# A change to a kernel

A Trainium2 kernel in Tile for eight cores. Each change is traced through the code before it is run; then its result is given, and at the end why.

## The inputs

From the reference program:

~~~python
D_MODEL = 1024
BATCH = 1
SEQ = 1024
DEPTH = 1
DEC_BATCH = 1
DEC_SEQ = 2048
PAST_LEN = 128
FOURIER_GROUPS = 4
FOURIER_GROUP_DIM = 128
FOURIER_WIDTH = FOURIER_GROUPS * FOURIER_GROUP_DIM
N_HEADS = 8
N_KV_HEADS = 2
HEAD_DIM = 64
ATTN_WIDTH = N_HEADS * HEAD_DIM
KV_WIDTH = N_KV_HEADS * HEAD_DIM
WINDOW = 128
BLOCK = 128
N_BUCKETS = 32
MAX_DISTANCE = 128
MIX_WIDTH = FOURIER_WIDTH + ATTN_WIDTH
IN_WIDTH = FOURIER_WIDTH + ATTN_WIDTH + 2 * KV_WIDTH
N_EXPERTS = 16
CAPACITY_FACTOR = 2
D_EXPERT = 1024
EPS = 1e-6
kernel_name = "hybrid_fnet_swa_ec_encoder"
_drawn_inputs = setup_float32
def setup_float32(seed: int = 0) -> dict:
    key = jax.random.key(0)
    ks = jax.random.split(key, 16)
    f32 = jnp.float32
    nrm = lambda k, shape, scale: jax.random.normal(k, shape, f32) * scale
    return {
        "x_prompt": nrm(ks[0], (BATCH, SEQ, D_MODEL), 1.0),
        "x_sample": nrm(ks[1], (DEC_BATCH, DEC_SEQ, D_MODEL), 1.0),
        "w_in": nrm(ks[2], (DEPTH, D_MODEL, IN_WIDTH), D_MODEL ** -0.5),
        "w_fourier": nrm(ks[3], (DEPTH, FOURIER_GROUPS, FOURIER_GROUP_DIM, FOURIER_GROUP_DIM), FOURIER_GROUP_DIM ** -0.5),
        "attn_sink": nrm(ks[4], (DEPTH, N_HEADS), 0.5),
        "rel_bias": nrm(ks[5], (N_BUCKETS, N_HEADS), 0.1),
        "w_out": nrm(ks[6], (DEPTH, MIX_WIDTH, D_MODEL), MIX_WIDTH ** -0.5),
        "norm_mix": 1.0 + nrm(ks[7], (DEPTH, D_MODEL), 0.02),
        "norm_ffn": 1.0 + nrm(ks[8], (DEPTH, D_MODEL), 0.02),
        "w_router": nrm(ks[9], (DEPTH, D_MODEL, N_EXPERTS), D_MODEL ** -0.5),
        "w_gate": nrm(ks[10], (DEPTH, N_EXPERTS, D_MODEL, D_EXPERT), D_MODEL ** -0.5),
        "w_up": nrm(ks[11], (DEPTH, N_EXPERTS, D_MODEL, D_EXPERT), D_MODEL ** -0.5),
        "w_down": nrm(ks[12], (DEPTH, N_EXPERTS, D_EXPERT, D_MODEL), D_EXPERT ** -0.5),
        "norm_final": 1.0 + nrm(ks[13], (D_MODEL,), 0.02),
    }
def setup_float32(seed=0):
    import zlib
    import numpy as np
    out = dict(_drawn_inputs(seed))
    spreads = {}
    factors = {'attn_sink': 8.0,
     'rel_bias': 5.646,
     'norm_mix': 4.055,
     'norm_ffn': 3.86,
     'norm_final': 2.745}
    for name, (base, spread) in spreads.items():
        noise = np.random.default_rng([zlib.crc32(name.encode()), seed]).standard_normal(out[name].shape)
        drawn = base * np.exp(spread * noise) if base else spread * noise
        out[name] = __import__('jax').numpy.asarray(drawn.astype(out[name].dtype))
    for name, factor in factors.items():
        out[name] = (out[name] * factor).astype(out[name].dtype)
    return out
def setup_inputs():
    return {k: jnp.asarray(v).astype(jnp.bfloat16) for k, v in setup_float32(0).items()}
~~~

## The kernel

This version passes the check below. Parts that the changes do not touch are left out, as marked.

~~~python
import ml_dtypes
import numpy as np
import concourse.bass as bass
import concourse.libnrt as libnrt
from concourse import mybir
from concourse.libnrt import PhysicalAddress
from concourse.kernels.custom_comms.operand import get_peer_info
BF = mybir.dt.bfloat16
F16 = mybir.dt.float16
F32 = mybir.dt.float32
U32 = mybir.dt.uint32
AF = mybir.ActivationFunctionType
ALU = mybir.AluOpType
AX = mybir.AxisListType
EPS = 1e-6
NEG = -1e30
GROUPS = [list(range(8))]
KM = 15
NIT = 6
SLO = -101.0
SHI = 0.5
def input_shard_spec():
    e = (None, ("core_a", "core_b", "hbm"), None, None)
    return {"w_gate": e, "w_up": e, "w_down": e}
def t5_bucket(rel):
    ret = np.where(rel > 0, 16, 0)
    n = np.abs(rel)
    large = 8 + (np.log(np.maximum(n, 1).astype(np.float32) / np.float32(8)) / np.float32(np.log(16.0)) * np.float32(8)).astype(np.int32)
    large = np.minimum(large, 15)
    return ret + np.where(n < 8, n, large)
def make_consts():
    c = {}
# ... lines 33 to 38 left out
    for core in range(8):
# ... lines 40 to 47 left out
    R, q = p // 16, p % 16
# ... lines 49 to 60 left out
    oh = np.zeros((33, 512), np.float32)
    oh[t5_bucket(rel), np.arange(512)] = 1
# ... lines 63 to 69 left out
    c["iota"] = np.tile(np.arange(256), (128, 1)).astype(np.float16)
# ... lines 71 to 89 left out
    for it in range(NIT):
# ... lines 91 to 93 left out
def kernel(tc, ins, outs):
    nc = tc.nc
    C = make_consts()
    K = {n: nc.inline_tensor(a, name="cst_" + n) for n, a in C.items()}
    pid = nc.partition_id()
    xp, xs = ins["x_prompt"][0], ins["x_sample"][0]
    Hd = [nc.dram_tensor("h_p", [1024, 1024], F16), nc.dram_tensor("h_s", [2048, 1024], F16)]
    Pd = [[nc.dram_tensor("p_p", [1024, 1024], BF)],
          [nc.dram_tensor("p_s0", [2048, 512], BF), nc.dram_tensor("p_s1", [2048, 512], BF)]]
    bd = nc.dram_tensor("bias_d", [8, 512], BF)
# ... lines 104 to 107 left out
    pb = ctx.enter_context(tc.sbuf_pool(name="mid", bufs=1))
    wg0 = ctx.enter_context(tc.sbuf_pool(name="wg0", bufs=1))
    psp = ctx.enter_context(tc.psum_pool(name="ps", bufs=8))
    def ps(shape, dt=F32):
        return psp.tile(shape, dt, tag="bank", name="bank")
    alt = [0]
    def evac(out, in_, eng=None):
        alt[0] += 1
        e = eng or ("v" if alt[0] % 2 else "s")
        if e == "v":
            return nc.vector.tensor_copy(out, in_)
        return nc.scalar.copy(out, in_)
    pacm = tc.sbuf_pool(name="ph1", bufs=1)
    pa = pacm.__enter__()
    def cload(pool, name, shape, dt, src=None, eng=None):
        t = pool.tile(shape, dt, name="c_" + name)
        (eng or nc.sync).dma_start(out=t[:], in_=K[name][:, :] if src is None else src)
        return t
    XS = [pa.tile([128, 8, 128], BF, name="XSp"), pa.tile([128, 8, 256], BF, name="XSs")]
    XC = [pa.tile([128, 8, 384], BF, name="XCp"), pa.tile([128, 8, 512], BF, name="XCs")]
    WI = pa.tile([128, 8, 1280], BF, name="WI")
    WG = WI[:].bitcast(F16)
    wi = ins["w_in"][0].rearrange("(k p) n -> p k n", p=128)
    def tload(dst, src):
        nc.sync.dma_start_transpose(out=dst, in_=src)
# ... lines 133 to 136 left out
    RB = pa.tile([33, 8], BF, name="RB")
# ... lines 138 to 140 left out
    gm = pa.tile([128, 8], BF, name="gm")
# ... lines 142 to 146 left out
    WF = pa.tile([128, 4, 128], BF, name="WF")
    nc.scalar.dma_start(out=WF[:], in_=ins["w_fourier"][0].rearrange("g c d -> c g d"))
    TW = pa.tile([128, 3, 3, 128], F16, name="TW")
# ... lines 150 to 152 left out
    sink = cp.tile([128, 8], BF, name="sink")
# ... lines 154 to 159 left out
    WO = pb.tile([128, 8, 1024], BF, name="WO", tag="big")
    nc.sync.dma_start(out=WO[:], in_=ins["w_out"][0].rearrange("(k p) n -> p k n", p=128))
    XR = cp.tile([128, 3, 1024], BF, name="XR")
# ... lines 163 to 165 left out
    GF = cp.tile([128, 1024], BF, name="GF")
    nc.sync.dma_start(out=GF[:], in_=ins["norm_ffn"][:, :].to_broadcast([128, 1024]))
    WR = cp.tile([128, 8, 16], BF, name="WR")
    nc.sync.dma_start(out=WR[:], in_=ins["w_router"][0].rearrange("(k p) e -> p k e", p=128))
    pfx = cload(cp, "pfx", [128, 512], F16, eng=nc.sync)
    steps = cload(cp, "steps", [128, NIT * 2 * KM], F32, eng=nc.sync)
    iota = cload(cp, "iota", [128, 256], F16, eng=nc.sync)
    val = cload(cp, "val", [128, 2 * 24 * 4], F16, eng=nc.sync)
    scan = cload(cp, "scan", [128, 96], F32, eng=nc.sync)
    GL = cp.tile([128, 1024], BF, name="GL")
    nc.sync.dma_start(out=GL[:], in_=ins["norm_final"][:].unsqueeze(0).to_broadcast([128, 1024]))
    W = {}
    chain = []
    def bulk(out, in_):
        i = nc.sync.dma_start(out=out, in_=in_)
        if len(chain) >= 2:
            tc.add_manual_dep(i.ins, chain[-2].ins.name, mybir.DependencyInfo(mybir.DependencyClass.Sync, mybir.DependencyReason.DATA), reason="bulk loads in pairs")
        chain.append(i)
    def wload(pool, n, e):
        t = pool.tile([128, 8, 1024], BF, name=f"{n}{e}")
        src = ins["w_" + n][0, e].rearrange("(k p) n -> p k n", p=128)
        for c in range(0, 8, 2):
            bulk(t[:, c:c + 2, :], src[:, c:c + 2, :])
        W[n, e] = t
    wload(wg0, "gate", 0)
    Z = pa.tile([128, 512], BF, name="Z")
# ... lines 192 to 195 left out
    epst = cp.tile([128, 1], F32, name="epst")
    nc.vector.memset(epst[:], EPS)
    mhalf = cp.tile([128, 1], F32, name="mhalf")
    nc.vector.memset(mhalf[:], -0.5)
    onesb = pa.tile([128, 128], BF, name="onesb")
    nc.vector.memset(onesb[:], 1.0 / 1024)
    gmf = pa.tile([128, 8], F32, name="gmf")
    nc.vector.tensor_copy(gmf[:], gm[:])
    sinkf = cp.tile([128, 8], F32, name="sinkf")
    nc.vector.tensor_scalar(sinkf[:], sink[:], -1.0, None, ALU.mult)
    pt = ps([8, 512])
    nc.tensor.matmul(pt[:], lhsT=RB[:, :], rhs=oneh[:, :], start=True, stop=True)
    bsb = pa.tile([8, 512], BF, name="bsb")
    nc.vector.tensor_copy(bsb[:], pt[:])
    nc.gpsimd.dma_start(out=bd[:, :], in_=bsb[:])
    B1 = pb.tile([128, 8, 384], BF, name="B1", tag="g6", bufs=2)
    src = bd[:, :]
    BQ = pa.tile([128, 8, 384], BF, name="BQ", tag="SQ", bufs=2)
    nc.gpsimd.dma_start(out=BQ[:], in_=bass.AP(tensor=src.tensor, offset=src.offset, ap=[[1, 128], [512, 8], [1, 384]]))
    CW = pa.tile([128, 4, 256], F16, name="CW")
    RBC = {}
    RTC = {}
    def stats(nm, X, n, tok):
        pt = ps([128, n])
        nt = n // 128
        if tok:
            pt2 = ps([128, 2 * nt])
        for kh in range(2):
            SQ = pa.tile([128, 4, n], BF, name="SQ" + nm, tag="SQ", bufs=2)
# ... lines 225 to 232 left out
        r = pa.tile([128, n], F32, name="rb" + nm)
# ... lines 234 to 236 left out
        if tok:
            r = pa.tile([128, nt], F32, name="rt" + nm)
# ... lines 239 to 251 left out
        pt = ps([128, 512])
# ... lines 253 to 255 left out
        pt = ps([128, 384])
        nc.tensor.matmul(pt[:], lhsT=flip[:], rhs=BQ[:, h, :], start=True, stop=True)
        evac(B1[:, h, :], pt[:])
    Y = pb.tile([128, 3, 2, 512], F16, name="Y", tag="g6", bufs=2)
    def fourier(seq):
        n = 128 * (1 + seq)
        zfT = pa.tile([128, 4, n], F16, name=f"zfT{seq}")
# ... lines 263 to 267 left out
        for t in range(seq, 1 + 2 * seq):
            l = t - seq
            UV = pa.tile([128, 2, 4, 128], F16, name="UV", tag="UV", bufs=2)
# ... lines 271 to 287 left out
    def qkv(seq):
        nq, nk = (128, 384) if seq == 0 else (256, 512)
        X, rb, rt = XC[seq], RBC[f"c{seq}"], RTC[f"c{seq}"]
        qT[seq] = pb.tile([128, 4, nq], F16, name=f"qT{seq}", tag="g4", bufs=4)
        KV = pb.tile([128, 3, nk], F16, name=f"KV{seq}", tag="g4", bufs=4)
        kT[seq] = (KV[:, 0, :], KV[:, 2, :])
        V[seq] = KV[:, 1, :].rearrange("p (t d) -> p t d", d=128)
        pt = ps([128, nk])
# ... lines 296 to 310 left out
    A = [pb.tile([128, 1, 8, 64], F16, name="Ap"), pb.tile([128, 2, 8, 64], F16, name="As")]
    def attend(seq):
        heads = [(b, h) for b in range(1 + seq) for h in range(8)]
        st = {}
        blk = {}
        def score(i):
            b, h = heads[i]
            if h == 0:
                nm = cp.tile([128, 8], F32, name="nm", tag="nm", bufs=2)
                den = cp.tile([128, 8], F32, name="den", tag="den", bufs=2)
                blk[b] = (nm, den)
            nm, den = blk[b]
            m, par, s = h // 2, h % 2, h // 4
            rows = slice(64 * par, 64 * par + 64)
            ed = {(0, 0): [(0, 0), (1, 256)], (1, 0): [(2, 0)], (1, 1): [(3, 256)]}[seq, b]
            sp = ps([128, 384])
            nc.tensor.matmul(sp[:], lhsT=qT[seq][rows, m, b * 128:(b + 1) * 128], rhs=kT[seq][s ^ par][rows, b * 128:b * 128 + 384], start=True, stop=False)
            for j, (v, c) in enumerate(ed):
                nc.tensor.matmul(sp[:, c:c + 128], lhsT=ident[:], rhs=edge[:, v, :], start=False, stop=j == len(ed) - 1)
            tt = pb.tile([128, 384], F32, name="tt", tag="tt", bufs=3)
            nc.vector.tensor_tensor_reduce(tt[:], sp[:], B1[:, h, :], -1.0, sinkf[:, h:h + 1], ALU.add, ALU.min, accum_out=nm[:, h:h + 1])
            P = pb.tile([128, 384], F16, name="P", tag="P", bufs=4)
            nc.scalar.activation(P[:], tt[:], AF.Exp, bias=nm[:, h:h + 1], scale=-1.0, accum_out=den[:, h:h + 1])
            st[i] = P
        def trans(i):
            P = st.pop(i)
            tp = ps([128, 3, 128], F16)
            for j in range(3):
                nc.tensor.transpose(tp[:, j, :], P[:, j * 128:(j + 1) * 128], ident[:])
            PT = pb.tile([128, 3, 128], F16, name="PT", tag="PT", bufs=3)
            evac(PT[:], tp[:], "s" if i % 8 in (1, 4, 6) else "v")
            st[i, "t"] = PT
        def apply(i):
            b, h = heads[i]
            s = h // 4
            PT = st.pop((i, "t"))
            if h == 0:
                blk[b, "o"] = ps([128, 8, 64])
            op = blk[b, "o"]
            for j in range(3):
                nc.tensor.matmul(op[:, h, :], lhsT=PT[:, j, :], rhs=V[seq][:, b + j, s * 64:s * 64 + 64], start=j == 0, stop=j == 2)
            if h == 7:
                nm, den = blk[b]
                ex = cp.tile([128, 8], F32, name="ex", tag="ex", bufs=2)
                nc.vector.tensor_tensor(ex[:], nm[:], sinkf[:], ALU.subtract)
                nc.scalar.activation(ex[:], ex[:], AF.Exp)
                nc.vector.tensor_tensor(den[:], den[:], ex[:], ALU.add)
                nc.vector.reciprocal(den[:], den[:])
                nc.vector.tensor_tensor(A[seq][:, b], op[:], den[:].unsqueeze(2).to_broadcast([128, 8, 64]), ALU.mult)
        for i in range(len(heads) + 3):
            if 2 <= i < len(heads) + 2:
                trans(i - 2)
            if i >= 3:
                apply(i - 3)
            if i < len(heads):
                score(i)
            yield
    YR = {}
    AR = {}
    def send(seq):
        if seq == 0:
            YR[0] = pb.tile([128, 1024], F16, name="YRp")
            AR[0] = pb.tile([128, 512], F16, name="ARp")
        else:
            YR[1] = pb.tile([128, 2, 1024], F16, name="YRs", tag="g4", bufs=4)
            AR[1] = pb.tile([128, 1024], F16, name="ARs")
        with tc.collective(replica_groups=GROUPS, shared_outs=[YR[seq][:], AR[seq][:]], sems=2, stream=f"s{seq}") as cc:
            s0, s1 = cc.sems
            i0 = 0
            if seq == 0:
                i0 += cc.remote_dma_broadcast_einops(YR[0][:], Y[:, 0].rearrange("p r f -> p (r f)"), remote_sem=s0, rearrange="R (S q) f -> S (R q) f")
            else:
                for i in range(2):
                    i0 += cc.remote_dma_broadcast_einops(YR[1][64 * i:64 * i + 64], Y[:, 1 + i].rearrange("p r f -> p (r f)"), remote_sem=s0, rearrange="R (S G q) f -> S (R q) G f", sizes={"G": 2})
            i1 = cc.remote_dma_broadcast_einops(AR[seq][:], A[seq][:].rearrange("p t h d -> p (t h d)"), remote_sem=s1, rearrange="R (S q) f -> S (R q) f")
            cc.wait_inc(s0, i0, acquire=[YR[seq][:]])
            cc.wait_inc(s1, i1, acquire=[AR[seq][:]])
    X1 = cp.tile([128, 3, 1024], F32, name="X1")
    SL = cp.tile([128, 3, 2, 16], F32, name="SL")
    ssx = cp.tile([128, 3, 2], F32, name="ssx")
    RS = [cp.tile([128, 8, 2, 2], F32, name="RSp"), cp.tile([128, 8, 4, 2], F32, name="RSs")]
    H2 = {}
    def rstd_of(ss, out):
        nc.gpsimd.tensor_scalar(out, ss, 1.0 / 1024, EPS, ALU.mult, ALU.add)
        nc.gpsimd.tensor_tensor(out, out, mhalf[:], ALU.pow)
    def mid(seq):
        nt = 1 + seq
        N = 128 * nt
        MT = pb.tile([128, 8, N], F16, name="MT", tag="MT")
        for m in range(4):
            pt = ps([128, N])
            for G in range(nt):
                if seq == 0:
                    o = pt[:]
                    ys = [YR[0][:, r * 512 + m * 128:r * 512 + m * 128 + 128] for r in range(2)]
                    ds = [d2[:, r * 128:(r + 1) * 128] for r in range(2)]
                else:
                    o = pt[:].rearrange("p (x q) -> p x q", q=16)[:, :, 8 * G:8 * G + 8]
                    ys = [YR[1][:, G, r * 512 + m * 128:r * 512 + m * 128 + 128] for r in range(2)]
                    ds = [d2[:, 256 + r * 128:256 + (r + 1) * 128].rearrange("p (x q) -> p x q", q=8) for r in range(2)]
                for r in range(2):
                    nc.tensor.matmul(o, lhsT=ys[r], rhs=ds[r], start=r == 0, stop=r == 1)
            evac(MT[:, m, :], pt[:])
        yield
        for i in range(nt):
            t = seq + i
            pt = ps([128, 4, 128], F16)
            for k in range(4):
                nc.tensor.transpose(pt[:, k, :], AR[seq][:, i * 512 + k * 128:i * 512 + (k + 1) * 128], ident[:])
            evac(MT[:, 4:8, i * 128:(i + 1) * 128], pt[:])
        yield
        for i in range(nt):
            t = seq + i
            for n in range(2):
                pt = ps([128, 512])
                for k in range(8):
                    nc.tensor.matmul(pt[:], lhsT=MT[:, k, i * 128:(i + 1) * 128], rhs=WO[:, k, n * 512:(n + 1) * 512], start=k == 0, stop=k == 7)
                nc.vector.tensor_tensor(X1[:, t, n * 512:(n + 1) * 512], pt[:], XR[:, t, n * 512:(n + 1) * 512], ALU.add)
                junk = pb.tile([128, 512], BF, name="junk_s", tag="junk")
                nc.scalar.activation(junk[:], X1[:, t, n * 512:(n + 1) * 512], AF.Square, accum_out=ssx[:, t, n:n + 1])
                yield
        for i in range(nt):
            t = seq + i
            rs = cp.tile([128, 1], F32, name="rsx", tag="rsx", bufs=2)
            nc.vector.tensor_tensor(rs[:], ssx[:, t, 0:1], ssx[:, t, 1:2], ALU.add)
            nc.scalar.activation(rs[:], rs[:], AF.Ln, bias=epst[:], scale=1.0 / 1024)
            nc.scalar.activation(rs[:], rs[:], AF.Exp, scale=-0.5)
            yield
            H2[t] = cp.tile([128, 1024], F16, name="H2", tag="H2", bufs=2)
            nc.vector.scalar_tensor_tensor(H2[t][:], X1[:, t, :], rs[:], GF[:], ALU.mult, ALU.mult)
            yield
        hTs = []
        for i in range(nt):
            t = seq + i
            pt = ps([128, 8, 128], F16)
            for k in range(8):
                nc.tensor.transpose(pt[:, k, :], H2[t][:, k * 128:(k + 1) * 128], ident[:])
            hT = pb.tile([128, 8, 128], F16, name="h2T", tag="h2T", bufs=2)
            evac(hT[:, 0:4], pt[:, 0:4], "s")
            evac(hT[:, 4:8], pt[:, 4:8], "v")
            hTs.append(hT)
            yield
        shs = []
        for i in range(nt):
# ... lines 455 to 458 left out
            mx = cp.tile([128, 1], F32, name="lmx", tag="lmx", bufs=2)
            nc.vector.reduce_max(mx[:], lg[:], axis=AX.X)
            sh = cp.tile([128, 16], F32, name="lsh", tag="lsh", bufs=2)
            nc.vector.tensor_scalar(sh[:], lg[:], mx[:], None, ALU.subtract)
            e = cp.tile([128, 16], F32, name="lex", tag="lex", bufs=2)
            sm = cp.tile([128, 1], F32, name="lsm", tag="lsm", bufs=2)
            nc.scalar.activation(e[:], sh[:], AF.Exp, accum_out=sm[:])
            ls = cp.tile([128, 1], F32, name="lls", tag="lls", bufs=2)
            nc.scalar.activation(ls[:], sm[:], AF.Ln)
            shs.append((sh, e, sm, ls))
            yield
        for i in range(nt):
            t = seq + i
            sh, e, sm, ls = shs[i]
            nc.vector.reciprocal(sm[:], sm[:])
            nc.vector.tensor_scalar(SL[:, t, 1, :], e[:], sm[:], None, ALU.mult)
            nc.vector.tensor_scalar(SL[:, t, 0, :], sh[:], ls[:], -100.0, ALU.subtract, ALU.max)
        with tc.collective(replica_groups=GROUPS, shared_outs=[Hd[seq][:, :], RS[seq][:]], sems=2, stream=f"s{seq}") as cc:
            s0, s1 = cc.sems
            inc0 = cc.remote_dma_broadcast_einops(RS[seq][:], SL[:, seq:seq + nt].rearrange("p t v (S e) -> p (t v) S e", S=8), remote_sem=s0, rearrange="R p t S e -> S p R t e")
            inc1 = 0
            for i in range(nt):
                o = Hd[seq][:, :].rearrange("(r t p) f -> t r p f", r=8, t=nt)[i]
                inc1 += cc.remote_dma_broadcast_einops(o, H2[seq + i][:], remote_sem=s1, repeat="R p f -> S R p f")
            cc.wait_inc(s0, inc0, acquire=[RS[seq][:]])
            cc.wait_inc(s1, inc1, acquire=[Hd[seq][:, :]])
        yield
    GT, IX = {}, {}
    p3 = cp
    def topk(seq):
        nt = 1 + seq
        ncol = 8 * nt
        cap = 128 * nt
        n = f"{seq}"
        s = p3.tile([128, 2, ncol], F32, name="s" + n)
        nc.vector.tensor_copy(s[:].rearrange("p e (t r) -> p e t r", t=nt), RS[seq][:].rearrange("p r (t v) e -> p e t r v", v=2)[:, :, :, :, 0])
        lo = p3.tile([128, 2], F32, name="lo" + n)
        nc.vector.memset(lo[:], SLO)
        hi = p3.tile([128, 2], F32, name="hi" + n)
        for it in range(NIT):
            T = p3.tile([128, 2, KM], F32, name="T", tag="T", bufs=2)
            nc.vector.tensor_tensor(T[:], steps[:, it * 2 * KM:(it + 1) * 2 * KM].rearrange("p (e m) -> p e m", e=2), lo[:].unsqueeze(2).to_broadcast([128, 2, KM]), ALU.add)
            M = p3.tile([128, 2, KM, ncol], F16, name="M", tag="M", bufs=1)
            nc.vector.tensor_tensor(M[:], s[:].unsqueeze(2).to_broadcast([128, 2, KM, ncol]), T[:].unsqueeze(3).to_broadcast([128, 2, KM, ncol]), ALU.is_ge)
            yield
            pt = ps([128, 2 * KM, ncol])
            nc.tensor.matmul(pt[:].rearrange("p a b -> p (a b)"), lhsT=pfx[:, 384:512], rhs=M[:].rearrange("p e m c -> p (e m c)"), start=True, stop=True)
            cnt = p3.tile([128, 2, KM], F32, name="cnt", tag="cnt", bufs=2)
            nc.vector.tensor_reduce(cnt[:].rearrange("p e m -> p (e m)"), pt[:], axis=AX.X, op=ALU.add)
            nc.vector.tensor_scalar(cnt[:], cnt[:], cap - 0.5, None, ALU.is_ge)
            mst = p3.tile([128, 2], F32, name="mst", tag="mst", bufs=2)
            nc.vector.tensor_reduce(mst[:], cnt[:], axis=AX.X, op=ALU.add)
            step = float(np.float32((SHI - SLO) / (KM + 1) ** (it + 1)))
            nc.vector.scalar_tensor_tensor(lo[:], mst[:], step, lo[:], ALU.mult, ALU.add)
        nc.vector.tensor_scalar(hi[:], lo[:], step, None, ALU.add)
        sel = p3.tile([128, 2, 2, ncol], F16, name="sel" + n)
        inc = p3.tile([128, 2, 2, ncol], F32, name="inc" + n)
        ge = p3.tile([128, 2, ncol], F32, name="ge" + n)
        nc.vector.tensor_tensor(sel[:, 0], s[:], hi[:].unsqueeze(2).to_broadcast([128, 2, ncol]), ALU.is_ge)
        nc.vector.tensor_tensor(ge[:], s[:], lo[:].unsqueeze(2).to_broadcast([128, 2, ncol]), ALU.is_ge)
        nc.vector.tensor_tensor(sel[:, 1], ge[:], sel[:, 0], ALU.subtract)
        sc = scan[:, 0:32] if seq == 0 else scan[:, 32:96]
        nc.vector.tensor_tensor_scan(inc[:].rearrange("p a e c -> p (a e c)"), sc, sel[:].rearrange("p a e c -> p (a e c)"), 0.0, ALU.mult, ALU.add)
        exc = p3.tile([128, 2, 2, ncol], F16, name="exc" + n)
        nc.vector.tensor_tensor(exc[:], inc[:], sel[:], ALU.subtract)
        tot = p3.tile([128, 4], F16, name="tot" + n)
        nc.vector.tensor_copy(tot[:], inc[:].rearrange("p a e c -> p (a e) c")[:, :, ncol - 1])
        yield
        pt = ps([128, 4 * ncol + 4])
# ... lines 528 to 532 left out
        pos = p3.tile([128, 4 * ncol + 4], F32, name="pos" + n)
# ... lines 534 to 540 left out
        nc.vector.tensor_tensor(pe, pe, pg, ALU.add)
        nc.vector.tensor_scalar(ge[:], ge[:], -4096.0, 4096.0, ALU.mult, ALU.add)
        nc.vector.tensor_tensor(pe, pe, ge[:], ALU.add)
        v0 = 0 if seq == 0 else 64
        vt = val[:, v0:v0 + 8 * ncol].rearrange("p (e c v) -> p e c v", e=2, v=4)
        gx = p3.tile([128, 2, ncol], F32, name="gx" + n)
        nc.vector.tensor_copy(gx[:].rearrange("p e (t r) -> p e t r", t=nt), RS[seq][:].rearrange("p r (t v) e -> p e t r v", v=2)[:, :, :, :, 1])
        nc.vector.tensor_copy(vt[:, :, :, 2], gx[:])
        nc.vector.tensor_tensor(vt[:, :, :, 3], gx[:], vt[:, :, :, 2], ALU.subtract)
        yield
        for e in range(2):
            pts = [ps([128, 4]) for _ in range(nt)]
            for c in range(ncol):
                oh = p3.tile([128, cap], F16, name="oh", tag="oh", bufs=4)
                (nc.gpsimd if c % 4 == 2 else nc.vector).tensor_scalar(oh[:], iota[:, 0:cap], pe[:, e, c:c + 1], None if c % 4 != 2 else 0.0, ALU.is_equal, ALU.bypass if c % 4 != 2 else ALU.add)
                for q in range(nt):
                    nc.tensor.matmul(pts[q][:], lhsT=oh[:, q * 128:(q + 1) * 128], rhs=vt[:, e, c, :], start=c == 0, stop=c == ncol - 1)
                if c % 4 == 3:
                    yield
            for q in range(nt):
                g4 = p3.tile([128, 4], F32, name=f"g4_{seq}{e}{q}")
                nc.vector.tensor_copy(g4[:], pts[q][:])
                ix = p3.tile([128, 1], U32, name=f"ix_{seq}{e}{q}")
                nc.vector.scalar_tensor_tensor(ix[:], g4[:, 0:1], 128.0, g4[:, 1:2], ALU.mult, ALU.add)
                gt = p3.tile([128, 1], F32, name=f"gt_{seq}{e}{q}")
                nc.vector.tensor_tensor(gt[:], g4[:, 2:3], g4[:, 3:4], ALU.add)
                IX[seq, e, q] = ix
                GT[seq, e, q] = gt
            gather(seq, e)
    HT = {}
    XT = {}
    def gather(seq, e):
        for q in range(1 + seq):
            xe = pb.tile([128, 1024], F16, name="xe", tag="g6", bufs=2)
            nc.gpsimd.indirect_dma_start(out=xe[:], out_offset=None, in_=Hd[seq][:, :], in_offset=bass.IndirectOffsetOnAxis(ap=IX[seq, e, q][:, 0:1], axis=0))
            XT[seq, e, q] = xe
    def gateup(seq, e):
        nt = 1 + seq
        N = 128 * nt
        xT = pb.tile([128, 8, N], F16, name="xT", tag="g4", bufs=4)
        for q in range(nt):
            xe = XT[seq, e, q]
            pt = ps([128, 8, 128], F16)
            for k in range(8):
                nc.tensor.transpose(pt[:, k, :], xe[:, k * 128:(k + 1) * 128], ident[:])
            evac(xT[:, 0:4, q * 128:(q + 1) * 128], pt[:, 0:4], "s")
            evac(xT[:, 4:8, q * 128:(q + 1) * 128], pt[:, 4:8], "v")
        hT = pb.tile([128, 8, N], BF, name="hidT", tag="g4", bufs=4)
        pend = []
        def act(f, pg, pu):
            sg = pb.tile([128, N], F32, name="sg", tag="tt", bufs=3)
            nc.scalar.activation(sg[:], pg[:], AF.Silu)
            nc.vector.tensor_tensor(hT[:, f, :], sg[:], pu[:], ALU.mult)
        HT[seq, e] = hT
        yield
        for f in range(8):
            pg = ps([128, N])
            for k in range(8):
                nc.tensor.matmul(pg[:], lhsT=W["gate", e][:, k, f * 128:(f + 1) * 128], rhs=xT[:, k, :], start=k == 0, stop=k == 7)
            pu = ps([128, N])
            for k in range(8):
                nc.tensor.matmul(pu[:], lhsT=W["up", e][:, k, f * 128:(f + 1) * 128], rhs=xT[:, k, :], start=k == 0, stop=k == 7)
            if pend:
                act(*pend.pop())
            pend.append((f, pg, pu))
            yield
        act(*pend.pop())
    def down(seq, e, half):
        w = 1024 if seq == 0 else 512
        prev = None
        for q in range(1 + seq):
            if seq == 0:
                ye = pb.tile([128, w], BF, name="ye", tag="junk")
            else:
                ye = pb.tile([128, w], BF, name="ye", tag="P", bufs=4)
            for n in range(w // 512):
                pt = ps([128, 512])
                c = half * 512 + n * 512
                for f in range(8):
                    nc.tensor.matmul(pt[:], lhsT=HT[seq, e][:, f, q * 128:(q + 1) * 128], rhs=W["down", e][:, f, c:c + 512], start=f == 0, stop=f == 7)
                nc.scalar.activation(ye[:, n * 512:n * 512 + 256], pt[:, 0:256], AF.Copy, scale=GT[seq, e, q][:])
                nc.vector.tensor_scalar(ye[:, n * 512 + 256:(n + 1) * 512], pt[:, 256:512], GT[seq, e, q][:], None, ALU.mult)
            i = nc.gpsimd.indirect_dma_start(out=Pd[seq][half][:, :], out_offset=bass.IndirectOffsetOnAxis(ap=IX[seq, e, q][:, 0:1], axis=0), in_=ye[:], in_offset=None, compute_op=ALU.add)
            if prev is not None:
                tc.declare_no_dep(i.ins, prev.ins, reason="one expert's slots name distinct rows")
            prev = i
            yield
    def partials(cc, sems, seq, half, MO):
        nt = 1 + seq
        D = Pd[seq][half][:, :]
        for t in range(nt):
            if seq == 0:
                inc = cc.remote_dma_broadcast_einops(MO[:, t], D, remote_sem=sems[t], rearrange="R (S p) f -> S p R f")
            else:
                inc = cc.remote_dma_broadcast_einops(MO[:, t], D.rearrange("(S t p) f -> t S p f", S=8, t=nt)[t], remote_sem=sems[t], rearrange="R S p f -> S p R f")
            cc.wait_inc(sems[t], inc, acquire=[MO[:, t]])
    def fold(seq, half, MO, t):
        w = 1024 // (1 + seq)
        for n in range(w // 512):
            pt = ps([128, 512])
            for r in range(8):
                nc.tensor.matmul(pt[:], lhsT=ident[:], rhs=MO[:, t, r, n * 512:(n + 1) * 512], start=r == 0, stop=r == 7)
            c = half * 512 + n * 512
            nc.vector.tensor_tensor(X1[:, seq + t, c:c + 512], X1[:, seq + t, c:c + 512], pt[:], ALU.add)
            junk = pb.tile([128, 512], BF, name="junk3", tag="junk")
            nc.scalar.activation(junk[:], X1[:, seq + t, c:c + 512], AF.Square, accum_out=ssf[:, seq + t, c // 512:c // 512 + 1])
    ssf = cp.tile([128, 3, 2], F32, name="ssf")
    def final(t):
        rs = cp.tile([128, 1], F32, name="rsf", tag="rsx", bufs=2)
        nc.vector.tensor_tensor(rs[:], ssf[:, t, 0:1], ssf[:, t, 1:2], ALU.add)
        rstd_of(rs[:], rs[:])
        FO = cp.tile([128, 1024], BF, name="FO", tag="H2", bufs=2)
        nc.vector.scalar_tensor_tensor(FO[:], X1[:, t, :], rs[:], GL[:], ALU.mult, ALU.mult)
        return FO
    def store(t, F, r):
        if t == 0:
            o = outs[0][0].rearrange("(h S q) d -> S h q d", h=8, S=8)[r]
        else:
            o = outs[1][0].rearrange("(h i S q) d -> i S h q d", h=8, i=2, S=8)[t - 1, r]
        (nc.sync if r % 2 else nc.scalar).dma_start(out=o, in_=F[:, r, :])
    def to_rank0(cc, sem, F, FO):
        for arm in tc.SwitchCoreId([mybir.EngineType.Pool]):
            r = arm.logical % 8
            pas = [PhysicalAddress.from_phys(libnrt.logical_to_physical_core_id(arm.logical - r + q, arm.node_id_4), node_id=arm.node_id_4) for q in range(8)]
            pi = get_peer_info(arm.pa, pas[0])
            cc.remote_dma(F[:, r, :], FO[:], remote_sem=sem, pid=pi.peer_pid, routing_id=pi.peer_routing_id, dma_engine_mask=pi.peer_dma_mask)
            if r == 0:
                n = sum(bin(get_peer_info(q, pas[0]).peer_dma_mask).count("1") for q in pas)
                cc.wait_inc(sem, n, acquire=[F[:]])
    def run(g, n=None):
        c = 0
        while n is None or c < n:
            try:
                next(g)
            except StopIteration:
                return False
            c += 1
        return True
    def weave(*gs):
        live = [[g, a, 0.0] for g, a in gs]
        while live:
            for it in list(live):
                it[2] += it[1]
                while it[2] >= 1:
                    it[2] -= 1
                    if not run(it[0], 1):
                        live.remove(it)
                        break
    fourier(0)
# ... lines 690 to 695 left out
    qkv(1)
    pacm.__exit__(None, None, None)
    pw = ctx.enter_context(tc.sbuf_pool(name="pw", bufs=1, reuse_waits="tile"))
    wload(pw, "up", 0)
    wload(pw, "down", 0)
    for n in ("gate", "up", "down"):
        wload(pw, n, 1)
    ET = mybir.EngineType
    with tc.manual_schedule(engines={ET.PE, ET.DVE, ET.Activation, ET.Pool}):
        at, mi, tk = attend(1), mid(0), topk(0)
        run(at, 3)
        for _ in range(10):
            run(mi, 1)
            run(at, 1)
        run(mi)
        run(at)
        send(1)
        run(tk, 4)
        weave((mid(1), 1.0), (tk, 0.8))
        g0 = gateup(0, 0)
        run(g0, 3)
        def moe0():
            yield from g0
            yield from gateup(0, 1)
            yield from down(0, 0, 0)
            yield from down(0, 1, 0)
        weave((topk(1), 1.0), (moe0(), 1.0))
    if True:
        run(gateup(1, 0))
        MP = pb.tile([128, 1, 8, 1024], BF, name="MP", tag="big")
        with tc.collective(replica_groups=GROUPS, shared_outs=[MP[:]], sems=1, stream="s0") as cc:
            partials(cc, cc.sems, 0, 0, MP)
        fold(0, 0, MP, 0)
        FO = final(0)
        FP = pb.tile([128, 8, 1024], BF, name="FP", tag="big")
        with tc.collective(replica_groups=GROUPS, shared_outs=[FP[:]], sems=1, stream="s0") as cc:
            inc = cc.remote_dma_broadcast_einops(FP[:], FO[:], remote_sem=cc.sems[0], repeat="R p f -> S p R f")
            cc.wait_inc(cc.sems[0], inc, acquire=[FP[:]])
        for r in range(8):
            store(0, FP, r)
        run(gateup(1, 1))
        MO = [pw.tile([128, 2, 8, 512], BF, name="MO", tag=t) for t in ("gate1", "up0")]
        F = [wg0.tile([128, 8, 1024], BF, name="F1", tag="gate0"), pw.tile([128, 8, 1024], BF, name="F2", tag="up1")]
# ... lines 739 to 741 left out
        with tc.collective(replica_groups=GROUPS, shared_outs=[MO[0][:], MO[1][:], F[0][:], F[1][:]], sems=6, stream="s1") as cc:
            run(down(1, 0, 0))
            run(down(1, 1, 0))
            partials(cc, cc.sems[0:2], 1, 0, MO[0])
            run(down(1, 0, 1))
            run(down(1, 1, 1))
            partials(cc, cc.sems[2:4], 1, 1, MO[1])
            for t in range(2):
                fold(1, 0, MO[0], t)
            for t in range(2):
                fold(1, 1, MO[1], t)
                FO = final(1 + t)
                to_rank0(cc, cc.sems[4 + t], F[t], FO)
# ... lines 755 to 759 left out
~~~

## The check

Each version is built for the chip and then run in the instruction-level simulator with its race detector on. The run must end, and the outputs must be finite and agree with the reference within bounds. A version can fail by a data race, a semaphore race, a deadlock, NaN or inf, wrong values, a read of memory that it has not written, or a refusal by the build. The simulator fills memory that was never written with NaN and refuses most reads of bytes that still belong to an earlier tile. Tile gives a tile its slot at its first write; tiles of one tag take their slots in the order in which the code first writes them, while other ready work may be reordered; a deadlock over slots is found when the kernel is built. The race detector takes semaphore waits and drains, with what follows from them, as order. Queue order serves between TensorE's matmuls and transposes, except in the row-tile case below; on another engine it does not order a compute instruction's write after an earlier compute instruction's read, whatever the distance. It also counts as data races, when nothing orders them, two engines on one PSUM bank and 32-partition quadrant, reads included; two matmuls from different row tiles of one tiling mode into one bank and quadrant; and two Pool instructions in which different Q7 cores both read or both write the same 16 partitions, the cores being counted from each operand's start partition. A wait on an engine's compute instruction covers its earlier compute instructions. Most reads of SBUF or PSUM bytes last written under another tensor's name are refused, padding included.

## Change 1, to the kernel above

~~~diff
--- before.py
+++ after.py
@@ -17,8 +17,8 @@
 GROUPS = [list(range(8))]
 KM = 15
 NIT = 6
-SLO = -101.0
-SHI = 0.5
+SLO = -127.0
+SHI = 1.0
 def input_shard_spec():
     e = (None, ("core_a", "core_b", "hbm"), None, None)
     return {"w_gate": e, "w_up": e, "w_down": e}
@@ -357,32 +357,32 @@
                 nc.vector.tensor_tensor(den[:], den[:], ex[:], ALU.add)
                 nc.vector.reciprocal(den[:], den[:])
                 nc.vector.tensor_tensor(A[seq][:, b], op[:], den[:].unsqueeze(2).to_broadcast([128, 8, 64]), ALU.mult)
-        for i in range(len(heads) + 3):
+        for i in range(len(heads) + 4):
+            if i < len(heads):
+                score(i)
             if 2 <= i < len(heads) + 2:
                 trans(i - 2)
-            if i >= 3:
-                apply(i - 3)
-            if i < len(heads):
-                score(i)
+            if i >= 4:
+                apply(i - 4)
             yield
     YR = {}
     AR = {}
+    def send_y(cc, sem, seq):
+        if seq == 0:
+            return cc.remote_dma_broadcast_einops(YR[0][:], Y[:, 0].rearrange("p r f -> p (r f)"), remote_sem=sem, rearrange="R (S q) f -> S (R q) f")
+        n = 0
+        for i in range(2):
+            n += cc.remote_dma_broadcast_einops(YR[1][64 * i:64 * i + 64], Y[:, 1 + i].rearrange("p r f -> p (r f)"), remote_sem=sem, rearrange="R (S G q) f -> S (R q) G f", sizes={"G": 2})
+        return n
+    def send_a(cc, sem, seq):
+        return cc.remote_dma_broadcast_einops(AR[seq][:], A[seq][:].rearrange("p t h d -> p (t h d)"), remote_sem=sem, rearrange="R (S q) f -> S (R q) f")
     def send(seq):
-        if seq == 0:
-            YR[0] = pb.tile([128, 1024], F16, name="YRp")
-            AR[0] = pb.tile([128, 512], F16, name="ARp")
-        else:
-            YR[1] = pb.tile([128, 2, 1024], F16, name="YRs", tag="g4", bufs=4)
-            AR[1] = pb.tile([128, 1024], F16, name="ARs")
+        YR[0] = pb.tile([128, 1024], F16, name="YRp")
+        AR[0] = pb.tile([128, 512], F16, name="ARp")
         with tc.collective(replica_groups=GROUPS, shared_outs=[YR[seq][:], AR[seq][:]], sems=2, stream=f"s{seq}") as cc:
             s0, s1 = cc.sems
-            i0 = 0
-            if seq == 0:
-                i0 += cc.remote_dma_broadcast_einops(YR[0][:], Y[:, 0].rearrange("p r f -> p (r f)"), remote_sem=s0, rearrange="R (S q) f -> S (R q) f")
-            else:
-                for i in range(2):
-                    i0 += cc.remote_dma_broadcast_einops(YR[1][64 * i:64 * i + 64], Y[:, 1 + i].rearrange("p r f -> p (r f)"), remote_sem=s0, rearrange="R (S G q) f -> S (R q) G f", sizes={"G": 2})
-            i1 = cc.remote_dma_broadcast_einops(AR[seq][:], A[seq][:].rearrange("p t h d -> p (t h d)"), remote_sem=s1, rearrange="R (S q) f -> S (R q) f")
+            i0 = send_y(cc, s0, seq)
+            i1 = send_a(cc, s1, seq)
             cc.wait_inc(s0, i0, acquire=[YR[seq][:]])
             cc.wait_inc(s1, i1, acquire=[AR[seq][:]])
     X1 = cp.tile([128, 3, 1024], F32, name="X1")
@@ -393,10 +393,12 @@
     def rstd_of(ss, out):
         nc.gpsimd.tensor_scalar(out, ss, 1.0 / 1024, EPS, ALU.mult, ALU.add)
         nc.gpsimd.tensor_tensor(out, out, mhalf[:], ALU.pow)
-    def mid(seq):
+    MTs, PJ = {}, {}
+    def mid_y(seq):
         nt = 1 + seq
         N = 128 * nt
         MT = pb.tile([128, 8, N], F16, name="MT", tag="MT")
+        MTs[seq] = MT
         for m in range(4):
             pt = ps([128, N])
             for G in range(nt):
@@ -411,33 +413,45 @@
                 for r in range(2):
                     nc.tensor.matmul(o, lhsT=ys[r], rhs=ds[r], start=r == 0, stop=r == 1)
             evac(MT[:, m, :], pt[:])
-        yield
+            if m % 2:
+                yield
         for i in range(nt):
-            t = seq + i
+            for n in range(2):
+                pt = ps([128, 512])
+                for k in range(4):
+                    nc.tensor.matmul(pt[:], lhsT=MT[:, k, i * 128:(i + 1) * 128], rhs=WO[:, k, n * 512:(n + 1) * 512], start=k == 0, stop=False)
+                PJ[seq, i, n] = pt
+                yield
+    def mid_a(seq):
+        nt = 1 + seq
+        MT = MTs[seq]
+        for i in range(nt):
             pt = ps([128, 4, 128], F16)
             for k in range(4):
                 nc.tensor.transpose(pt[:, k, :], AR[seq][:, i * 512 + k * 128:i * 512 + (k + 1) * 128], ident[:])
-            evac(MT[:, 4:8, i * 128:(i + 1) * 128], pt[:])
+            nc.scalar.copy(MT[:, 4:6, i * 128:(i + 1) * 128], pt[:, 0:2])
+            nc.vector.tensor_copy(MT[:, 6:8, i * 128:(i + 1) * 128], pt[:, 2:4])
         yield
         for i in range(nt):
             t = seq + i
             for n in range(2):
-                pt = ps([128, 512])
-                for k in range(8):
-                    nc.tensor.matmul(pt[:], lhsT=MT[:, k, i * 128:(i + 1) * 128], rhs=WO[:, k, n * 512:(n + 1) * 512], start=k == 0, stop=k == 7)
-                nc.vector.tensor_tensor(X1[:, t, n * 512:(n + 1) * 512], pt[:], XR[:, t, n * 512:(n + 1) * 512], ALU.add)
+                pt = PJ[seq, i, n]
+                c = slice(n * 512, (n + 1) * 512)
+                for k in range(4, 8):
+                    nc.tensor.matmul(pt[:], lhsT=MT[:, k, i * 128:(i + 1) * 128], rhs=WO[:, k, c], start=False, stop=k == 7)
+                nc.vector.tensor_tensor(X1[:, t, c], pt[:], XR[:, t, c], ALU.add)
                 junk = pb.tile([128, 512], BF, name="junk_s", tag="junk")
-                nc.scalar.activation(junk[:], X1[:, t, n * 512:(n + 1) * 512], AF.Square, accum_out=ssx[:, t, n:n + 1])
+                nc.scalar.activation(junk[:], X1[:, t, c], AF.Square, accum_out=ssx[:, t, n:n + 1])
+                nc.vector.tensor_tensor(pt[:], X1[:, t, c], GF[:, c], ALU.mult)
                 yield
-        for i in range(nt):
-            t = seq + i
             rs = cp.tile([128, 1], F32, name="rsx", tag="rsx", bufs=2)
             nc.vector.tensor_tensor(rs[:], ssx[:, t, 0:1], ssx[:, t, 1:2], ALU.add)
             nc.scalar.activation(rs[:], rs[:], AF.Ln, bias=epst[:], scale=1.0 / 1024)
             nc.scalar.activation(rs[:], rs[:], AF.Exp, scale=-0.5)
             yield
             H2[t] = cp.tile([128, 1024], F16, name="H2", tag="H2", bufs=2)
-            nc.vector.scalar_tensor_tensor(H2[t][:], X1[:, t, :], rs[:], GF[:], ALU.mult, ALU.mult)
+            nc.vector.tensor_scalar(H2[t][:, 0:512], PJ[seq, i, 0][:], rs[:], None, ALU.mult)
+            nc.scalar.activation(H2[t][:, 512:1024], PJ[seq, i, 1][:], AF.Copy, scale=rs[:])
             yield
         hTs = []
         for i in range(nt):
@@ -473,16 +487,17 @@
             nc.vector.reciprocal(sm[:], sm[:])
             nc.vector.tensor_scalar(SL[:, t, 1, :], e[:], sm[:], None, ALU.mult)
             nc.vector.tensor_scalar(SL[:, t, 0, :], sh[:], ls[:], -100.0, ALU.subtract, ALU.max)
-        with tc.collective(replica_groups=GROUPS, shared_outs=[Hd[seq][:, :], RS[seq][:]], sems=2, stream=f"s{seq}") as cc:
-            s0, s1 = cc.sems
-            inc0 = cc.remote_dma_broadcast_einops(RS[seq][:], SL[:, seq:seq + nt].rearrange("p t v (S e) -> p (t v) S e", S=8), remote_sem=s0, rearrange="R p t S e -> S p R t e")
-            inc1 = 0
-            for i in range(nt):
-                o = Hd[seq][:, :].rearrange("(r t p) f -> t r p f", r=8, t=nt)[i]
-                inc1 += cc.remote_dma_broadcast_einops(o, H2[seq + i][:], remote_sem=s1, repeat="R p f -> S R p f")
-            cc.wait_inc(s0, inc0, acquire=[RS[seq][:]])
-            cc.wait_inc(s1, inc1, acquire=[Hd[seq][:, :]])
         yield
+    def send_rs(cc, sem, seq):
+        nt = 1 + seq
+        return cc.remote_dma_broadcast_einops(RS[seq][:], SL[:, seq:seq + nt].rearrange("p t v (S e) -> p (t v) S e", S=8), remote_sem=sem, rearrange="R p t S e -> S p R t e")
+    def send_h(cc, sem, seq):
+        nt = 1 + seq
+        n = 0
+        for i in range(nt):
+            o = Hd[seq][:, :].rearrange("(r t p) f -> t r p f", r=8, t=nt)[i]
+            n += cc.remote_dma_broadcast_einops(o, H2[seq + i][:], remote_sem=sem, repeat="R p f -> S R p f")
+        return n
     GT, IX = {}, {}
     p3 = cp
     def topk(seq):
@@ -495,20 +510,32 @@
         lo = p3.tile([128, 2], F32, name="lo" + n)
         nc.vector.memset(lo[:], SLO)
         hi = p3.tile([128, 2], F32, name="hi" + n)
+        T = [p3.tile([128, KM], F32, name=f"T{e}", tag=f"T{e}") for e in range(2)]
+        base = p3.tile([128, 2, KM], F32, name="base", tag="base")
+        M = [p3.tile([128, KM, ncol], F16, name=f"M{e}", tag=f"M{e}") for e in range(2)]
+        cnt = [p3.tile([128, KM], F32, name=f"cnt{e}", tag=f"cnt{e}") for e in range(2)]
+        mst = p3.tile([128, 2], F32, name="mst", tag="mst")
+        def stp(it):
+            return steps[:, it * 2 * KM:(it + 1) * 2 * KM].rearrange("p (e m) -> p e m", e=2)
+        for e in range(2):
+            nc.vector.tensor_scalar(T[e][:], stp(0)[:, e], SLO, None, ALU.add)
         for it in range(NIT):
-            T = p3.tile([128, 2, KM], F32, name="T", tag="T", bufs=2)
-            nc.vector.tensor_tensor(T[:], steps[:, it * 2 * KM:(it + 1) * 2 * KM].rearrange("p (e m) -> p e m", e=2), lo[:].unsqueeze(2).to_broadcast([128, 2, KM]), ALU.add)
-            M = p3.tile([128, 2, KM, ncol], F16, name="M", tag="M", bufs=1)
-            nc.vector.tensor_tensor(M[:], s[:].unsqueeze(2).to_broadcast([128, 2, KM, ncol]), T[:].unsqueeze(3).to_broadcast([128, 2, KM, ncol]), ALU.is_ge)
+            step = float(np.float32((SHI - SLO) / (KM + 1) ** (it + 1)))
+            for e in range(2):
+                nc.vector.tensor_tensor(M[e][:], s[:, e].unsqueeze(1).to_broadcast([128, KM, ncol]), T[e][:].unsqueeze(2).to_broadcast([128, KM, ncol]), ALU.is_ge)
+            if it < NIT - 1:
+                nc.gpsimd.tensor_tensor(base[:], stp(it + 1), lo[:].unsqueeze(2).to_broadcast([128, 2, KM]), ALU.add)
             yield
-            pt = ps([128, 2 * KM, ncol])
-            nc.tensor.matmul(pt[:].rearrange("p a b -> p (a b)"), lhsT=pfx[:, 384:512], rhs=M[:].rearrange("p e m c -> p (e m c)"), start=True, stop=True)
-            cnt = p3.tile([128, 2, KM], F32, name="cnt", tag="cnt", bufs=2)
-            nc.vector.tensor_reduce(cnt[:].rearrange("p e m -> p (e m)"), pt[:], axis=AX.X, op=ALU.add)
-            nc.vector.tensor_scalar(cnt[:], cnt[:], cap - 0.5, None, ALU.is_ge)
-            mst = p3.tile([128, 2], F32, name="mst", tag="mst", bufs=2)
-            nc.vector.tensor_reduce(mst[:], cnt[:], axis=AX.X, op=ALU.add)
-            step = float(np.float32((SHI - SLO) / (KM + 1) ** (it + 1)))
+            pts = [ps([128, KM, ncol]) for e in range(2)]
+            for e in range(2):
+                nc.tensor.matmul(pts[e][:].rearrange("p a b -> p (a b)"), lhsT=pfx[:, 384:512], rhs=M[e][:].rearrange("p m c -> p (m c)"), start=True, stop=True)
+            for e in range(2):
+                nc.vector.tensor_reduce(cnt[e][:], pts[e][:], axis=AX.X, op=ALU.add)
+            for e in range(2):
+                nc.vector.tensor_scalar(cnt[e][:], cnt[e][:], cap - 0.5, 0.0, ALU.is_ge, ALU.add, accum_out=mst[:, e:e + 1])
+            if it < NIT - 1:
+                for e in range(2):
+                    nc.vector.scalar_tensor_tensor(T[e][:], mst[:, e:e + 1].to_broadcast([128, KM]), step, base[:, e], ALU.mult, ALU.add)
             nc.vector.scalar_tensor_tensor(lo[:], mst[:], step, lo[:], ALU.mult, ALU.add)
         nc.vector.tensor_scalar(hi[:], lo[:], step, None, ALU.add)
         sel = p3.tile([128, 2, 2, ncol], F16, name="sel" + n)
@@ -548,14 +575,24 @@
         nc.vector.tensor_copy(vt[:, :, :, 2], gx[:])
         nc.vector.tensor_tensor(vt[:, :, :, 3], gx[:], vt[:, :, :, 2], ALU.subtract)
         yield
+        npool = 1 + seq
+        ohp = {}
+        for e in range(2):
+            for c in range(ncol - npool, ncol):
+                oh = pb.tile([128, cap], F16, name="ohp", tag="P", bufs=4)
+                nc.gpsimd.tensor_scalar(oh[:], iota[:, 0:cap], pe[:, e, c:c + 1], 0.0, ALU.is_equal, ALU.add)
+                ohp[e, c] = oh
         for e in range(2):
             pts = [ps([128, 4]) for _ in range(nt)]
             for c in range(ncol):
-                oh = p3.tile([128, cap], F16, name="oh", tag="oh", bufs=4)
-                (nc.gpsimd if c % 4 == 2 else nc.vector).tensor_scalar(oh[:], iota[:, 0:cap], pe[:, e, c:c + 1], None if c % 4 != 2 else 0.0, ALU.is_equal, ALU.bypass if c % 4 != 2 else ALU.add)
+                if (e, c) in ohp:
+                    oh = ohp[e, c]
+                else:
+                    oh = p3.tile([128, cap], F16, name="oh", tag="oh", bufs=4)
+                    nc.vector.tensor_scalar(oh[:], iota[:, 0:cap], pe[:, e, c:c + 1], None, ALU.is_equal)
                 for q in range(nt):
                     nc.tensor.matmul(pts[q][:], lhsT=oh[:, q * 128:(q + 1) * 128], rhs=vt[:, e, c, :], start=c == 0, stop=c == ncol - 1)
-                if c % 4 == 3:
+                if c % 8 == 7:
                     yield
             for q in range(nt):
                 g4 = p3.tile([128, 4], F32, name=f"g4_{seq}{e}{q}")
@@ -569,10 +606,14 @@
             gather(seq, e)
     HT = {}
     XT = {}
+    XE = []
     def gather(seq, e):
+        if not XE:
+            XE.extend(pb.tile([128, 3, 1024], F16, name="XE", tag="g6", bufs=2) for _ in range(2))
         for q in range(1 + seq):
-            xe = pb.tile([128, 1024], F16, name="xe", tag="g6", bufs=2)
-            nc.gpsimd.indirect_dma_start(out=xe[:], out_offset=None, in_=Hd[seq][:, :], in_offset=bass.IndirectOffsetOnAxis(ap=IX[seq, e, q][:, 0:1], axis=0))
+            i = {(0, 0, 0): 0, (0, 1, 0): 1, (1, 0, 0): 2, (1, 0, 1): 3, (1, 1, 0): 4, (1, 1, 1): 5}[seq, e, q]
+            xe = XE[i // 3][:, i % 3, :]
+            nc.gpsimd.indirect_dma_start(out=xe, out_offset=None, in_=Hd[seq][:, :], in_offset=bass.IndirectOffsetOnAxis(ap=IX[seq, e, q][:, 0:1], axis=0))
             XT[seq, e, q] = xe
     def gateup(seq, e):
         nt = 1 + seq
@@ -597,6 +638,7 @@
             pg = ps([128, N])
             for k in range(8):
                 nc.tensor.matmul(pg[:], lhsT=W["gate", e][:, k, f * 128:(f + 1) * 128], rhs=xT[:, k, :], start=k == 0, stop=k == 7)
+            yield
             pu = ps([128, N])
             for k in range(8):
                 nc.tensor.matmul(pu[:], lhsT=W["up", e][:, k, f * 128:(f + 1) * 128], rhs=xT[:, k, :], start=k == 0, stop=k == 7)
@@ -657,8 +699,8 @@
             o = outs[0][0].rearrange("(h S q) d -> S h q d", h=8, S=8)[r]
         else:
             o = outs[1][0].rearrange("(h i S q) d -> i S h q d", h=8, i=2, S=8)[t - 1, r]
-        (nc.sync if r % 2 else nc.scalar).dma_start(out=o, in_=F[:, r, :])
-    def to_rank0(cc, sem, F, FO):
+        (nc.scalar if r % 2 and t == 2 else nc.sync).dma_start(out=o, in_=F[:, r, :])
+    def to_rank0(cc, sem, F, FO, waits=()):
         for arm in tc.SwitchCoreId([mybir.EngineType.Pool]):
             r = arm.logical % 8
             pas = [PhysicalAddress.from_phys(libnrt.logical_to_physical_core_id(arm.logical - r + q, arm.node_id_4), node_id=arm.node_id_4) for q in range(8)]
@@ -666,7 +708,8 @@
             cc.remote_dma(F[:, r, :], FO[:], remote_sem=sem, pid=pi.peer_pid, routing_id=pi.peer_routing_id, dma_engine_mask=pi.peer_dma_mask)
             if r == 0:
                 n = sum(bin(get_peer_info(q, pas[0]).peer_dma_mask).count("1") for q in pas)
-                cc.wait_inc(sem, n, acquire=[F[:]])
+                for sw, Fw in waits:
+                    cc.wait_inc(sw, n, acquire=[Fw[:]])
     def run(g, n=None):
         c = 0
         while n is None or c < n:
@@ -702,24 +745,43 @@
         wload(pw, n, 1)
     ET = mybir.EngineType
     with tc.manual_schedule(engines={ET.PE, ET.DVE, ET.Activation, ET.Pool}):
-        at, mi, tk = attend(1), mid(0), topk(0)
-        run(at, 3)
-        for _ in range(10):
-            run(mi, 1)
-            run(at, 1)
-        run(mi)
-        run(at)
-        send(1)
-        run(tk, 4)
-        weave((mid(1), 1.0), (tk, 0.8))
-        g0 = gateup(0, 0)
-        run(g0, 3)
-        def moe0():
-            yield from g0
-            yield from gateup(0, 1)
-            yield from down(0, 0, 0)
-            yield from down(0, 1, 0)
-        weave((topk(1), 1.0), (moe0(), 1.0))
+        YR[1] = pb.tile([128, 2, 1024], F16, name="YRs", tag="g4", bufs=4)
+        AR[1] = pb.tile([128, 1024], F16, name="ARs")
+        with tc.collective(replica_groups=GROUPS, shared_outs=[YR[1][:], AR[1][:], RS[0][:], RS[1][:], Hd[0][:, :], Hd[1][:, :]], sems=6, stream="s1") as cc:
+            sy, sa, sr0, sh0, sr1, sh1 = cc.sems
+            ny = send_y(cc, sy, 1)
+            at = attend(1)
+            def mid0():
+                yield from mid_y(0)
+                yield from mid_a(0)
+            mi = mid0()
+            run(at, 4)
+            while run(mi, 1):
+                run(at, 1)
+            nr0 = send_rs(cc, sr0, 0)
+            run(at)
+            na = send_a(cc, sa, 1)
+            nh0 = send_h(cc, sh0, 0)
+            cc.wait_inc(sy, ny, acquire=[YR[1][:]])
+            cc.wait_inc(sr0, nr0, acquire=[RS[0][:]])
+            tk = topk(0)
+            weave((mid_y(1), 1.0), (tk, 1.0))
+            cc.wait_inc(sa, na, acquire=[AR[1][:]])
+            run(mid_a(1))
+            nr1 = send_rs(cc, sr1, 1)
+            nh1 = send_h(cc, sh1, 1)
+            cc.wait_inc(sh0, nh0, acquire=[Hd[0][:, :]])
+            run(tk)
+            g0 = gateup(0, 0)
+            run(g0, 3)
+            cc.wait_inc(sr1, nr1, acquire=[RS[1][:]])
+            cc.wait_inc(sh1, nh1, acquire=[Hd[1][:, :]])
+            def moe0():
+                yield from g0
+                yield from gateup(0, 1)
+                yield from down(0, 0, 0)
+                yield from down(0, 1, 0)
+            weave((topk(1), 1.0), (moe0(), 2.0))
     if True:
         run(gateup(1, 0))
         MP = pb.tile([128, 1, 8, 1024], BF, name="MP", tag="big")
@@ -751,7 +813,7 @@
             for t in range(2):
                 fold(1, 1, MO[1], t)
                 FO = final(1 + t)
-                to_rank0(cc, cc.sems[4 + t], F[t], FO)
+                to_rank0(cc, cc.sems[4 + t], F[t], FO, [] if t == 0 else [(cc.sems[4 + q], F[q]) for q in range(2)])
         for t in range(2):
             for r in range(8):
                 store(1 + t, F[t], r)
~~~

### Trace

1. The diff, in order.
- `SLO`/`SHI` become -127 and 1.0: `lo`, `step`, T.
- `attend`: score first, apply at `i - 4`, one more trip; tags P, PT, tt.
- `send` splits into `send_y` and `send_a`; YR[1] and AR[1] move out (g4).
- `mid` splits into `mid_y` and `mid_a`; `PJ` banks stay open; H2 is read from PSUM.
- The collective in `mid` goes; `send_rs` and `send_h` appear without waits.
- `topk` works per expert: T0/T1, base, M0/M1, cnt0/cnt1, mst; `ohp` goes to tag P.
- `gather` uses two XE tiles (g6).
- `gateup` gains a yield; `store` changes queues; `to_rank0` takes `waits`.
- One s1 collective with six semaphores surrounds the phase.

2. Search constants. `step` is 128/16^(it+1), a power of two; scores are clamped at -100, above -127. The lines that build `steps` are in a left-out part and are not guessed at. Next thresholds: `base = stp(it+1) + lo`, with `lo` still old, then T = `mst*step + base`, and afterwards `lo += mst*step`. That is the same threshold as before. At it = 0, T is `stp(0) + SLO`. `base` is written on trips 0 to 4 and read on trips 0 to 4.

3. Attend slots. At trip i, P(i) is written while P(i-1) and P(i-2) are live; P(i-4) was consumed by `trans` at trip i-2, so three of four slots are held. PT: `trans(i-2)` writes while PT(i-3) and PT(i-4) wait for `apply`; PT(i-5) was consumed at trip i-1. Three of three, and it progresses. With 16 heads, 20 trips end with `apply(15)` at i = 19. That hunk is sound.

4. PSUM banks. `mid_y(0)` holds 2 PJ banks beside one `op` and transients. `mid_y(1)` holds 4, and topk(0) beside it needs 2 pts per search trip, or 1 held at the gather stage. In the last weave `gateup` can hold pend's 2, pg and pu, with topk's 2: six, plus a transient. None passes eight. Does a PJ group survive the other matmuls? Each PJ tile has its own bank, and the PSUM page of the Trainium skill says `first_mm` clears only its own bank on the written quadrants, so the k = 4..7 matmuls with `start=False` add to the right partial sum.

5. PJ reuse. After X1 is formed, `nc.vector.tensor_tensor(pt[:], X1[:, t, c], GF[:, c], ALU.mult)` writes fp32 into the bank, which VectorE may do. H2's first half reads bank n = 0 on VectorE and its second half bank n = 1 on ScalarE: different banks. The values are X1·GF·rs, as before.

6. Tags. g4: YRs is the fifth tile after qT0, KV0, qT1 and KV1; qT0 and KV0 end with attend(0), which must precede the first `mid(0)`, although its call is in left-out lines. P: topk(0) writes 2 `ohp` tiles and topk(1) writes 4, when all the earlier ones are consumed; the slot size is already 1024 bytes through `ye`. g6: XE takes 6144 bytes, as Y and B1 do, and their last uses (`send_y(1)`, attend(1)) precede the first gather. H2[2] needs H2[0]'s slot; its readers `send_h(0)` and the transposes come earlier in program order.

7. Waits, since the block removed from `mid` contained `cc.wait_inc(s0, inc0, acquire=[RS[seq][:]])` and `cc.wait_inc(s1, inc1, acquire=[Hd[seq][:, :]])`. Consumers now:
- YR[1] is read in `mid_y(1)`, after the `sy` wait.
- RS[0] is read in topk(0), after the `sr0` wait.
- AR[1] is read in `mid_a(1)`, after the `sa` wait.
- RS[1] and Hd[1] are read in topk(1), after `sr1` and `sh1`.
- Hd[0] is read by `gather(0, e)` inside topk(0). Where does that fall against `cc.wait_inc(sh0, nh0, acquire=[Hd[0][:, :]])`, written just before `run(tk)`?

8. That depends on whether `weave` leaves any of `tk` over. Its loop is `while live:`, and an entry leaves only when `run` returns False. It does not stop when the first generator ends. `mid_y(1)` yields at m = 1 and m = 3, then 4 times for (i, n): 6 yields, ending on turn 7. topk(0) yields 6 times in the search, once after `tot`, once after `vt`, then with ncol = 8 once per expert at c = 7: 10 yields, ending on turn 11. Both weights are 1.0.

Turns 1 to 6 advance both; turn 7 removes `mid_y(1)`; turns 8 to 10 advance tk alone. Turn 10 resumes after expert 0's yield, makes IX[0,0,0], calls `gather(0, 0)` and yields at expert 1's c = 7. Turn 11 calls `gather(0, 1)` and ends. The later `run(tk)` meets an exhausted generator and emits nothing.

9. So both indirect DMAs with `in_=Hd[seq][:, :]`, seq = 0, are emitted before the `sh0` wait. Could another wait order them? Before them stand `wait_inc(sy, ...)` and `wait_inc(sr0, ...)`. Each peer issues `send_y`, then `send_rs(0)`, `send_a` and `send_h(0)`, so `sy` and `sr0` count transfers issued before `send_h(0)`. Receipt of scores says nothing about H rows.

Even `sa`, which comes later still, would cover only A. The DMA page of the Trainium skill says a DMA that reads what another wrote needs that DMA's completion semaphore, and that the queue does not supply the order. The rows come from all eight cores, so local tile tracking of this core's own `send_h` does not cover the other cores' writes.

10. Could the bytes simply be there in time? The search and one-hot work follow `sr0`, so the rows may well have landed when the gather runs, giving right values. The order is still missing on every schedule. If they had not landed, the gather would read unwritten DRAM; that is the timing-dependent form of the same defect.

11. Remaining places. `gather`'s XE slices are written before `gateup` reads them: (0,e,0) use indices 0 and 1, seq 1 uses 2 to 5. In `to_rank0`, at t = 1 rank 0 waits on both semaphores with acquires of F[0] and F[1] before the stores. The new Pool operations touch only SBUF: `base`, `ohp`, iota and pe all start at partition 0. The Pool waits form no cycle that shows: every send a peer must make precedes the matching wait in each core's order.

12. Weighing. Slots, banks, accumulation and arithmetic hold. The certain fault is the gather of Hd[0] ahead of the only wait that covers the peers' writes, because `weave` exhausts `tk`. The race detector should report the remote writes to h_p against the indirect read. Less likely forms are an unwritten read, if the transfer is slow, or a builder check on an unacquired shared output, which the printed lines do not show. The forecast is a data race in DRAM.

Verdict before the run: it fails with a data race (chance of passing: 8 in 100).

### Result

The version failed with a data race.

~~~text
concourse.bass_interp.WorkerRaceCondition: Worker process crashed during simulation: 1 (exit code 1), 2 (exit code 1), 3 (exit code 1), 4 (exit code 1), 5 (exit code 1), 6 (exit code 1), 7 (exit code 1), 8 (exit code 1)
Worker 1 raised bass_rust.RaceCondition: Multi-core race on h_p: prior op issued by core 0, current op issued by core 0 (detected on core 0)
READ(h_p) without proper synchronization with prior op WRITE(h_p) that updates collective_5_88 to 2, but this READ only waited on collective_5_88 >= 0. The current op is SDMA packet #6 on SWDGE queue 0 (qPoolDynamic) engine 0.
Prior Instruction I-1279 :  PL RemoteDMABroadcastHostgenTriggerAnt wait:S[DMAHOSTGEN0_88]>=32 out=[dt.float16@h_p_set:[[1, 1], [1, 1048576]]] in=[dt.float16@H2_1146_set:[[1024, 128], [1, 1024]]] contiguous_bytes=2048 remote_sem=106 remote_sem_name=collective_5_88 local_sem_update=SyncUpdate(sync_type='semaphore', id=129, ant_name='DMAHOSTGEN0_88', update_mode='sem-add-imm', update_value=16, update_reg=None) src_stride_d=0 src_stride_i=262144 src_stride_j=0 dst_stride_s=262144 dst_stride_i=2048 dst_stride_j=0 dim_i=128 dim_j=1 dst_shared=False cce=0 cce_dtype=0 replica_group_size=8 port_peer_on [cut]
Current Instruction I-1489 :  PL DMACopy wait:S[DVE_88]>=204 out=[dt.float16@XE_1485_set:[[3072, 128], [1, 1024]]] in=[dt.float16@h_p_set:[[1024, 1024], [1, 1024]], dt.uint32@ix_000_1481_set:[[1, 128], [1, 1]], R[Pool_last_index_1487]] queue=qPoolDynamic mode=Copy oob_is_err=True cce_op=AluOpType.bypass single_packet=False ant_dge_precooked=False  update:S[DMASW6_88]+=16 layer=timed_kernel
Prior Instruction Traceback:
File "kernel.py", line 764, in kernel
nh0 = send_h(cc, sh0, 0)
File "kernel.py", line 499, in send_h
n += cc.remote_dma_broadcast_einops(o, H2[seq + i][:], remote_sem=sem, repeat="R p f -> S R p f")
~~~

## Trying a fix

Steps 8 and 9 found this fault. The prior write of `h_p` is `send_h`, raising `collective_5_88` to 2; the current read, I-1489 with `ix_000`, waited for 0. `gather(0, 1)` shares it. The `sh0` declaration must precede `weave`, where both gathers are emitted.

~~~diff
--- before.py
+++ after.py
@@ -765,4 +765,5 @@
             cc.wait_inc(sy, ny, acquire=[YR[1][:]])
             cc.wait_inc(sr0, nr0, acquire=[RS[0][:]])
+            cc.wait_inc(sh0, nh0, acquire=[Hd[0][:, :]])
             tk = topk(0)
             weave((mid_y(1), 1.0), (tk, 1.0))
@@ -771,5 +772,4 @@
             nr1 = send_rs(cc, sr1, 1)
             nh1 = send_h(cc, sh1, 1)
-            cc.wait_inc(sh0, nh0, acquire=[Hd[0][:, :]])
             run(tk)
             g0 = gateup(0, 0)
~~~

`wait_inc` executes nothing and binds later accesses of `Hd[0]`, so both gathers now wait for all the H rows, while the search does not. A gather can hold Pool before `send_rs(1)`, but every core issues `send_h(0)` earlier, so no cycle arises. The count `nh0` is unchanged. The risk is a second fault hidden until now, in the late waits of `to_rank0`, the XE slots or the values; the trace found these sound. Chance of passing: 80 in 100.

The patched version passed the check.

The run passed, which confirms that both gathers are ordered behind the H rows by a declaration naming `Hd[0]`; the patched version was not run on a chip. The patch cures the fault and keeps every part of the change. The calls `send_rs(cc, sr1, 1)` and `send_h(cc, sh1, 1)` follow the gathers in the code, so a gather waiting on Pool can hold them back.

## Why change 1 failed

The deciding rule is a settled fact about the tools: `cc.wait_inc` by default executes nothing, and of this core's reads and writes of the buffers in `acquire=`, only those written after it wait for the count. Before the change, the collective inside `mid` declared the wait for `Hd[seq]`, and `mid(0)` was run to its end before topk(0) reached its gathers.

On a chip the fault is real: no printed wait makes the gather follow the rows of h_p, and the DMA page requires the first DMA's completion semaphore for such a read. A peer sends H only after the rest of its attend(1), so a late peer's rows could be missing or stale. How often is not run.

The trace in hindsight. Step 8 decided it. Its counts hold on recount of the printed yields: 6 for mid_y(1), 10 for topk(0), gathers on turns 10 and 11. Step 9 ruled out the other semaphores correctly.

Step 11 takes the `wait_inc` calls for waits in "The Pool waits form no cycle" and "rank 0 waits on both semaphores": these calls are declarations that hold no engine. Step 1 is false in "YR[1] and AR[1] move out (g4)": only YRs has tag g4; ARs has none.

Steps 9 and 12 stress peers' writes; the reported write is core 0's own broadcast, so tile tracking did not order the gather behind the landing of even this core's own rows, although step 9 lets a reader suppose that it did. The result bears out the missing order in step 10; whether the peers' rows had landed it does not show. Step 6's attend(0) call and step 11's `pe` rested partly on left-out lines. The patched version passed with those places unchanged.

To carry over. When a collective's sends and its `cc.wait_inc` declarations are pulled apart, count the generator's yields to find where each read of the sent data, and each write that must follow it in that buffer, is emitted, and check that it comes after the declaration naming that buffer.
